# A change to a kernel

A Trainium2 kernel in Tile. Each change is traced through the code before it is run; then its result is given, and at the end why.

## The inputs

From the reference program:

~~~python
D_MODEL = 1024
BATCH = 1
SEQ = 1024
DEPTH = 1
ML_WIDTH = D_MODEL
ML_HEADS = 4
ML_HEAD_DIM = ML_WIDTH // ML_HEADS
ML_CHUNK = 128
CONV_WIDTH = 5
DA_WIDTH = D_MODEL
DA_HEADS = 8
DA_V_DIM = DA_WIDTH // DA_HEADS
DA_QK_DIM = DA_V_DIM // 2
Q_BLOCK = 128
ROPE_THETA = 10000.0
NORM_EPS = 1e-6
SEG_SIZES = (ML_WIDTH,) * 5 + (4 * ML_HEADS,) + (DA_WIDTH,) * 4 + (D_MODEL,) * 2
PROJ_WIDTH = sum(SEG_SIZES)
kernel_name = "hybrid_mlstm_diffattn_gated_block"
_drawn_inputs = setup_inputs
def setup_inputs(seed: int = 0) -> dict:
    key = jax.random.key(seed)
    ks = jax.random.split(key, 14)
    f32 = jnp.float32
    x = jax.random.normal(ks[0], (BATCH, SEQ, D_MODEL), f32)
    positions = (jnp.arange(SEQ, dtype=jnp.int32)[None, :]
                 + jax.random.randint(ks[1], (BATCH, 1), 0, 1024, dtype=jnp.int32))
    norm_g = 1.0 + 0.02 * jax.random.normal(ks[2], (DEPTH, D_MODEL), f32)
    w_in = jax.random.normal(ks[3], (DEPTH, D_MODEL, PROJ_WIDTH), f32) * D_MODEL ** -0.5
    zeros_h = jnp.zeros((ML_HEADS,), f32)
    f_off = jnp.linspace(3.0, 6.0, ML_HEADS, dtype=f32)
    gate_offsets = jnp.stack([zeros_h, f_off, zeros_h, f_off])
    ml_gate_b = 0.1 * jax.random.normal(ks[4], (DEPTH, 4, ML_HEADS), f32) + gate_offsets[None]
    ml_conv_w = jax.random.normal(ks[5], (DEPTH, CONV_WIDTH, 2 * ML_WIDTH), f32) * CONV_WIDTH ** -0.5
    ml_norm_g = 1.0 + 0.02 * jax.random.normal(ks[6], (DEPTH, ML_HEADS, ML_HEAD_DIM), f32)
    da_lambda = 0.1 * jax.random.normal(ks[7], (DEPTH, 4, DA_QK_DIM), f32)
    da_subln_g = 1.0 + 0.02 * jax.random.normal(ks[8], (DEPTH, DA_V_DIM), f32)
    gate_b = 0.02 * jax.random.normal(ks[9], (DEPTH, 2, D_MODEL), f32)
    w_branch_a = jax.random.normal(ks[10], (DEPTH, ML_WIDTH, D_MODEL), f32) * ML_WIDTH ** -0.5
    w_branch_b = jax.random.normal(ks[11], (DEPTH, DA_WIDTH, D_MODEL), f32) * DA_WIDTH ** -0.5
    w_out = jax.random.normal(ks[12], (DEPTH, D_MODEL, D_MODEL), f32) * D_MODEL ** -0.5
    final_g = 1.0 + 0.02 * jax.random.normal(ks[13], (D_MODEL,), f32)
    return {"x": x, "positions": positions, "norm_g": norm_g, "w_in": w_in,
            "ml_gate_b": ml_gate_b, "ml_conv_w": ml_conv_w, "ml_norm_g": ml_norm_g,
            "da_lambda": da_lambda, "da_subln_g": da_subln_g, "gate_b": gate_b,
            "w_branch_a": w_branch_a, "w_branch_b": w_branch_b, "w_out": w_out,
            "final_g": final_g}
def setup_inputs(seed=0):
    import zlib
    import numpy as np
    out = dict(_drawn_inputs(seed))
    spreads = {}
    factors = {'norm_g': 4.497, 'ml_norm_g': 8.0, 'da_subln_g': 8.0, 'gate_b': 8.0, 'final_g': 2.741}
    for name, (base, spread) in spreads.items():
        noise = np.random.default_rng([zlib.crc32(name.encode()), seed]).standard_normal(out[name].shape)
        drawn = base * np.exp(spread * noise) if base else spread * noise
        out[name] = __import__('jax').numpy.asarray(drawn.astype(out[name].dtype))
    for name, factor in factors.items():
        out[name] = (out[name] * factor).astype(out[name].dtype)
    return out
~~~

## The kernel

This version passes the check below. Parts that the changes do not touch are left out, as marked.

~~~python
import numpy as np
import concourse.bass as bass
import concourse.tile as tile
from concourse import mybir
from concourse.masks import make_identity
F32 = mybir.dt.float32
F32R = mybir.dt.float32r
I32 = mybir.dt.int32
AF = mybir.ActivationFunctionType
ALU = mybir.AluOpType
AX = mybir.AxisListType
S = 1024
D = 1024
EPS = 1e-6
NH_A, DH = 4, 256
NH_B = 8
L = 256
NC = S // L
NB = L // 128
LAMBDA_INIT = 0.8 - 0.6 * float(np.exp(-0.0))
OFF = dict(aq=0, ak=1024, av=2048, ao=3072, az=4096, ag=5120, bq=5136, bk=6160, bv=7184, bz=8208, ga=9232, gb=10256)
PI = float(np.pi)
def two_pi_parts():
    full = 2.0 * np.pi
    p1 = np.floor(full * 2.0 ** 9) / 2.0 ** 9
    p2 = np.floor((full - p1) * 2.0 ** 21) / 2.0 ** 21
# ... lines 27 to 33 stand in the diff
           PO=1.7, Wh=0.3, W=2.0, STh=2.1, ST=4.9, th=1.8, t=4.1, aq=9.0, outh=6.6, out=14.0, G=18.9)
class Unit:
    __slots__ = ("cost", "fn", "keys", "tag", "hold", "name", "after", "lane")
    def __init__(self, cost, fn, keys=(), tag=None, hold=0.0, name=None, after=(), lane=0):
        self.cost, self.fn, self.keys = cost, fn, keys
        self.tag, self.hold, self.name, self.after, self.lane = tag, hold, name, after, lane
def wide(t):
    return t.rearrange("p k e -> p (k e)").rearrange("p (k e) -> p k e", e=256)
class Weaver:
    def __init__(self):
        self.now, self.free, self.ends, self.banks, self.out, self.coming = 0.0, {}, {}, {}, [], set()
# ... lines 45 to 61 left out
    def add(self, *units):
        for u in units:
            self.put(u)
    def weave(self, *lists):
        lanes = {}
        for i, un in enumerate(lists):
            total, c = sum(u.cost for u in un) or 1.0, 0.0
            for u in un:
                lanes.setdefault((i, u.lane), []).append((c / total, u))
                c += u.cost
        self.coming = {u.name for un in lists for u in un if u.name}
        heads = list(lanes.values())
        while heads:
            best = min(heads, key=lambda l: (max(self.ready(l[0][1]), self.now), l[0][0]))
            u = best.pop(0)[1]
            self.put(u)
            self.coming.discard(u.name)
            heads = [l for l in heads if l]
class Block:
# ... lines 81 to 86 left out
        self.ml, self.opening = False, True
        for n in ("w1", "w2", "wy", "wr"):
            setattr(self, n, _Late(self, "_" + n))
        self.gc = {}
# ... lines 91 to 94 left out
    def tr(self, out, in_):
        k = in_.shape[0]
        self.t.transpose(out, in_, self.ident[0:k, 0:k])
    def rsqrt(self, pool, ssq, scale, bias, name, bufs=1):
# ... lines 99 to 171 left out
        for seg, i in self.pairs[p]:
# ... lines 173 to 178 left out
        _, p, f = key
# ... lines 180 to 186 left out
        H, Lo = t[:, 0:4], t[:, 4:8]
        lo, hi = slice(0, 4), slice(4, 8)
# ... lines 189 to 216 left out
        T = lambda i: (self.TH[i], self.TL[i])
# ... lines 218 to 306 left out
        last = {}
# ... lines 308 to 310 left out
        nxt = 0
# ... lines 312 to 322 left out
    PIECES = 8
    def proj(self, key, half, done, H=None, name=None):
# ... lines 325 to 328 left out
                box["ps"] = self.psA.tile([128, 512], F32, name="pj", tag="pj", bufs=2)
# ... lines 330 to 338 left out
        un = [Unit(MM * step, lambda i=i: piece(i), (key,)) for i in range(self.PIECES)]
        un[-1].name = name
        return un
    def v_units(self, seg, n, done, after=()):
        box = {}
        def piece(s2, g):
            if g == 0:
                box["ps"] = self.psA.tile([128, 2, 256], F32, name="pj", tag="pj", bufs=2)
            ps = box["ps"]
            i, kh, k0 = g // 4, (g // 2) % 2, 2 * (g % 2)
            wH, wL = (wide(x) for x in self.wt[(seg, n, kh)])
            s = 2 * s2 + i
            c = slice((s % 4) * 128, (s % 4) * 128 + 128)
            for k in range(k0, k0 + 2):
                hH, hL = (x[s // 4][:, 4 * kh + k, c] for x in (self.hH, self.hL))
                for m, (l, r) in enumerate(((hH, wH), (hL, wH), (hH, wL))):
                    self.t.matmul(ps[:, i, :], lhsT=l, rhs=r[:, k, :], start=(kh == 0 and k == 0 and m == 0),
                                  stop=(kh == 1 and k == 3 and m == 2))
            if g == 7:
                done(s2, ps)
        return [Unit(6 * TP, lambda s2=s2, g=g: piece(s2, g), ((seg, n, (g // 2) % 2),), after=after)
                for s2 in range(4) for g in range(8)]
# ... lines 361 to 363 left out
        A, q, cp = self.A, self.a, self.const
# ... lines 365 to 371 left out
        A, q, cp = self.A, self.q, self.const
# ... lines 373 to 383 left out
        ps = self.bank("T")
# ... lines 385 to 388 left out
        v, cp = self.v, self.const
        ps = self.bank("T")
# ... lines 391 to 408 left out
        ssq = pool.tile([128, 1], F32, name="ssqx", bufs=2)
        sq = pool.tile([128, D], F32, name="sq", tag="sq", bufs=2)
        self.a.activation(out=sq, in_=x, func=AF.Square, accum_out=ssq)
        rs = self.rsqrt(pool, ssq, 1.0 / D, EPS, f"rs{i}", bufs=2)
# ... lines 413 to 419 left out
    def first_part(self, pool, j):
        k, i = j % 4, j // 4
        if i == 0:
            self.f[k] = pool.tile([128, D], F32, name="f", tag=f"x{k}").rearrange("p (i s) -> p i s", i=2)
        self.a.mul(self.f[k][:, i], self.xps[j], self.g_in[:, j:j + 1])
    def sums(self, pool, k, half):
        v, p, fb = self.v, self.p, lambda x: x.bitcast(F32)
        f, ps, g = self.f[k], self.xps[k + 4 * half], self.g_in[:, k + 4 * half:k + 4 * half + 1]
# ... lines 428 to 431 left out
        t1, t2 = self.t12[:, 0:512], self.t12[:, 512:1024]
# ... lines 433 to 440 left out
        ps = self.bank("T")
# ... lines 442 to 451 left out
    def lam(self, pool):
        v, a = self.v, self.a
        lp = self.lp
        pr = pool.tile([128, 2, 64], F32, name="pr")
        v.tensor_tensor(out=pr, in0=lp[:, 0::2, :], in1=lp[:, 1::2, :], op=ALU.mult)
        sm = pool.tile([128, 2], F32, name="sm")
        v.tensor_reduce(out=sm, in_=pr, axis=AX.X, op=ALU.add)
        v_e = pool.tile([128, 2], F32, name="v_e")
        a.activation(out=v_e, in_=sm, func=AF.Exp)
        self.nlam = self.const.tile([128, 1], F32, name="nlam")
        v.scalar_tensor_tensor(out=self.nlam, in0=v_e[:, 1:2], scalar=-LAMBDA_INIT, in1=v_e[:, 0:1],
                               op0=ALU.add, op1=ALU.subtract)
    def angles(self, pool):
# ... lines 465 to 467 left out
        ps = self.bank("T")
# ... lines 469 to 471 left out
        t3 = lambda n: pool.tile([128, 8, 32], F32, name=n)
        ang, nh, nl, u = t3("ang"), t3("nh"), t3("nl"), t3("u")
# ... lines 474 to 479 left out
        v.tensor_tensor(out=u, in0=u, in1=nh, op=ALU.subtract)
        v.tensor_scalar(out=nl, in0=u, scalar1=magic, scalar2=None, op0=ALU.add)
        v.tensor_scalar(out=nl, in0=nl, scalar1=-magic, scalar2=None, op0=ALU.add)
        for part in two_pi_parts():
            for n in (nh, nl):
                v.scalar_tensor_tensor(out=ang, in0=n, scalar=-part, in1=ang, op0=ALU.mult, op1=ALU.add)
        lim = float(np.nextafter(np.float32(PI), np.float32(0)))
        v.tensor_scalar(out=ang, in0=ang, scalar1=lim, scalar2=-lim, op0=ALU.min, op1=ALU.max)
# ... lines 488 to 493 stand in the diff
        scol = pool.tile([128, 1], F32, name="scol")
        v.memset(scol, 1.0)
        v.memset(scol[0:64], 0.125)
        self.scol = scol
        self.reps = []
        for i, src in enumerate((cs, sn)):
            rep = pool.tile([128, D], F32, name="rep", tag=f"x{4 + i}").rearrange("p (k a b) -> p k a b", k=8, a=4)
            v.tensor_copy(rep, src.unsqueeze(2).broadcast_to([128, 8, 4, 32]))
            self.reps.append(rep)
    def tables(self, i, g):
        if g == 0:
            t = self.tab.tile([128, S], F32, name=("cosT", "sinT")[i])
            setattr(self, ("cosT", "sinT")[i], t)
        dst = getattr(self, ("cosT", "sinT")[i])
        ps = self.bank("T")
        for k in range(4):
            self.tr(ps[:, k * 128:(k + 1) * 128], self.reps[i][:, 4 * g + k].rearrange("p a b -> p (a b)"))
# ... lines 511 to 521 stand in the diff
            X["used"] += w
            return X["sm"][0:64, X["used"] - w:X["used"]]
        def products(half, part):
            if part == 0:
                X["ps"] = self.psA.tile([128, 512], F32, name="pj", tag="pj", bufs=2)
            if half == 0 and part == 0:
                X["gts"] = self.wpool.tile([128, 8, 128], F32, name="gts", tag="raw").rearrange("p k e -> p (k e)")[0:16]
            ps, w = X["ps"], self.wt[("ag",)][0][:, :, 0:48]
# ... lines 530 to 534 left out
            if part == 1:
                gt = X["gts"][:, half * 512:(half + 1) * 512]
# ... lines 537 to 639 left out
    def gate_units(self, seg, i):
        key = ("w_in", OFF[seg] + 128 * i)
        idx = (0 if seg == "ga" else 8) + i
        def done(half, ps):
            t = self.wpool.tile([128, 512], F32, name="gt", tag="gt")
            self.a.activation(out=t, in_=ps, func=AF.Tanh, scale=0.5, bias=self.gbh[:, idx:idx + 1])
            self.q.dma_start(out=self.tg[seg][i][:, half * 512:(half + 1) * 512], in_=t)
        return sum((self.proj(key, half, lambda ps, half=half: done(half, ps)) for half in range(2)), [])
    def da_proj(self, h, st):
        A, v, a, p, q = self.A, self.v, self.a, self.p, self.q
        w1 = self.w1
# ... lines 651 to 658 left out
        def second(half, pb):
# ... lines 660 to 662 left out
            qH = w1.tile([128, 2, 512], F32R, name="qH", tag="qH", bufs=3)
            qL = w1.tile([128, 2, 512], F32R, name="qL", tag="qL", bufs=3)
            st["q", half] = (qH, qL)
            m = st["m"]
            hl = w1.tile([128, 4, 512], F32R, name="hl", tag="hl", bufs=1)
# ... lines 668 to 686 left out
        qk = []
        for half in range(2):
# ... lines 689 to 691 left out
        for half in range(2):
            z[(half + 1) * self.PIECES - 1].after = ((("G", h - 1, half), LAG["G"]),)
        return qk, z
    def da_v(self, n, sts):
        a, v, w1 = self.a, self.v, self.w1
        def done(s2, ps):
            for i, st in enumerate(sts):
                if s2 == 0:
                    st["v"] = tuple(w1.tile([128, 8, 128], F32R, name=f"v{x}", tag=f"v{x}", bufs=3) for x in "HL")
                vH, vL = (x[:, 2 * s2:2 * s2 + 2, :] for x in st["v"])
                src = ps[:, :, 128 * i:128 * i + 128]
# ... lines 703 to 708 stand in the diff
            if t == 0 and j == 0:
                st["Z"] = w1.tile([128, 2, 8], F32, name="Z", tag="Z", bufs=2)
                st["ms"] = w1.tile([128, 8], F32, name="ms", tag="ms", bufs=2)
                st["att"] = w1.tile([128, S], F32, name="att", tag="att", bufs=1)
            qH, qL = st["q", t // 4]
            c = slice((t % 4) * 128, (t % 4) * 128 + 128)
            Z = st["Z"]
            ps = self.bank("S", (128, S))
            for x, first in ((qH, True), (qL, False)):
# ... lines 718 to 732 left out
        def transposes(t, g):
            pt = st["p", t]
            s = slice((t % 2) * 128, (t % 2) * 128 + 128)
            if t % 2 == 0:
                st["pT", t // 2, g] = (w1.tile([128, 4, 256], F32R, name="pH", tag="pH", bufs=2),
                                       w1.tile([128, 4, 256], F32R, name="pL", tag="pL", bufs=2))
            pH, pL = st["pT", t // 2, g]
            ps = self.bank("T", (128, 4, 128))
            for i in range(4):
                self.tr(ps[:, i, :], pt[:, (4 * g + i) * 128:(4 * g + i + 1) * 128])
            a.copy(pH[:, :, s], ps)
            v.tensor_tensor(out=pL[:, :, s], in0=ps, in1=pH[:, :, s].bitcast(F32), op=ALU.subtract)
        def pv(t2, g):
            vH, vL = st["v"]
            if g == 0:
                st["pv"] = self.bank("PV")
            ps = st["pv"]
            pH, pL = st.pop(("pT", t2, g))
            for i in range(4):
                k = 4 * g + i
                for m, (l, r) in enumerate(((vH, pH), (vH, pL), (vL, pH))):
                    self.t.matmul(ps[:, 0:256], lhsT=l[:, k, :], rhs=r[:, i, :], start=(k == 0 and m == 0), stop=(k == 7 and m == 2))
            if g == 1:
                a.copy(st["att"][:, t2 * 256:(t2 + 1) * 256], ps[:, 0:256])
        def squares(t2):
            pt = self.bank("PV")
# ... lines 759 to 765 left out
            if t2 == 3:
# ... lines 767 to 769 left out
                rs = self.rsqrt(w1, st["ms"], 1.0 / 128.0, zz, "rb")
# ... lines 771 to 775 left out
        def finish():
            rs = st["rs"]
# ... lines 778 to 796 left out
        return dict(
            S=lambda t, j: Unit(4 * MM, lambda: scores(t, j), tag="S", hold=LAG["Sh"], name=("S", h, t, j), after=((("qk", h), LAG["qk"]),)),
            T=lambda t, g: Unit(4 * TP, lambda: transposes(t, g), tag="T", hold=LAG["Th"], name=("T", h, t, g),
                                after=((("S", h, t, 1), LAG["T"]),)),
            PV=lambda t2, g: Unit(12 * TP, lambda: pv(t2, g), tag="PV" if g == 0 else None, hold=LAG["PVh"], name=("PV", h, t2, g),
                                  after=((("T", h, 2 * t2 + 1, g), LAG["PV"]),)),
            M=lambda t2: Unit(2 * TP, lambda: squares(t2), tag="PV", hold=LAG["Mh"], name=("M", h, t2),
                              after=((("PV", h, t2, 1), LAG["M"]), (("z", h if t2 == 3 else -1), 0.0))),
            G=lambda half: Unit(0.0, lambda: scale(half), name=("G", h, half)),
            F=lambda: Unit(TP, finish, tag="PV", hold=LAG["Fh"], after=((("M", h, 3), LAG["F"]),)))
    @staticmethod
    def da_cycle(cur, prev, t):
        before = cur if t > 0 else prev
        un = []
# ... lines 811 to 815 left out
        if prev and t in (4, 5):
            un.append(prev["G"](t - 4))
        own = cur if t >= 3 else prev
        pair = ((t - 1) // 2 - 1) % 4
        if own and t % 2 == 1:
            un += [own["PV"](pair, 0), own["PV"](pair, 1)]
        if before:
            un.append(before["T"]((t - 1) % 8, 0))
        if cur:
            un.append(cur["S"](t, 1))
        if prev and t == 3:
            un.append(prev["F"]())
# ... lines 828 to 861 stand in the diff
        row = lambda c: n * NC + c
        loc = {}
        def prep():
            st["gb"] = []
            for d in range(2):
                t = w2.tile([128, S], F32, name=f"gb{d}", tag=f"gb{d}", bufs=1)
                q.dma_start(out=t, in_=self.gg[d, n * NC:(n + 1) * NC, :].rearrange("(o c) t -> o (c t)", o=1)
                            .broadcast_to([128, S]))
                st["gb"].append(t)
            st["ssq"] = w2.tile([128, 8], F32, name="ssq", tag="ssq", bufs=2)
        def weigh(c, d):
            kH = w2.tile([128, NB, DH], F32R, name="kwH", tag="kwH", bufs=1)
            kL = w2.tile([128, NB, DH], F32R, name="kwL", tag="kwL", bufs=1)
            both = 0 < c < NC - 1
            if both and d == 0:
                pt = loc["kn"][:, c - 1]
            else:
                pt = self.bank("T", (128, NB, DH))
# ... lines 880 to 886 stand in the diff
                a.copy(loc["kn"][:, c - 1], pt)
            for b in range(NB):
                w = gc["ws"][:, row(c), b, d:d + 1]
                a.mul(kH[:, b, :], pt[:, b], w)
                v.scalar_tensor_tensor(out=kL[:, b, :], in0=pt[:, b], scalar=w, in1=kH[:, b, :].bitcast(F32),
                                       op0=ALU.mult, op1=ALU.subtract)
            loc["kw"] = (kH, kL)
        def state(c, d, i):
            vH, vL = st["v"]
            kH, kL = loc["kw"]
# ... lines 897 to 903 stand in the diff
            pairs = []
            for b in range(NB):
                s = c * NB + b
                pairs += [(kH[:, b, k], vH[:, s, :]), (kH[:, b, k], vL[:, s, :]), (kL[:, b, k], vH[:, s, :])]
            self.mm(ps[:, 0:DH + 2], pairs)
            if prev is None:
                v.tensor_copy(C[:, i, :], ps[:, 0:DH + 2])
            else:
                v.scalar_tensor_tensor(out=C[:, i, :], in0=prev[:, i, :], scalar=self.dec[:, d, row(c):row(c) + 1],
                                       in1=ps[:, 0:DH + 2], op0=ALU.mult, op1=ALU.add)
        def split(c):
            for d in range(2):
                if (d, c) in ((0, 0), (1, NC - 1)):
                    continue
                C = loc["C", d, c]
                CH = w2.tile([128, 2, DH + 2], F32R, name=f"CH{d}", tag=f"CH{d}", bufs=1)
                CL = w2.tile([128, 2, DH + 2], F32R, name=f"CL{d}", tag=f"CL{d}", bufs=1)
# ... lines 921 to 941 stand in the diff
                pairs = []
# ... lines 943 to 972 stand in the diff
            al = t2("al")
            v.tensor_tensor(out=al, in0=r, in1=si, op=ALU.mult)
            dw = 1 if b == 0 else 0
            Wc = Ws[dw]
            v.tensor_scalar(out=Wc, in0=Wc, scalar1=r[:, dw:dw + 1], scalar2=None, op0=ALU.mult)
# ... lines 978 to 984 stand in the diff
                v.scalar_tensor_tensor(out=h, in0=inter[:, d, 0:DH], scalar=al[:, d:d + 1], in1=h, op0=ALU.mult, op1=ALU.add)
            loc["W", tt] = Wc
            if b == NB - 1 and c < NC - 1:
                split(c + 1)
        def transposes(tt):
            Wc = loc.pop(("W", tt))
            pt = self.bank("T", (128, 4, 128))
            for i in range(NB):
                self.tr(pt[:, i, :], Wc[:, i * 128:(i + 1) * 128])
            WH = w2.tile([128, NB, 128], F32R, name="WH", tag="WH", bufs=2)
            WL = w2.tile([128, NB, 128], F32R, name="WL", tag="WL", bufs=2)
            a.copy(WH, pt[:, 0:NB])
            v.tensor_tensor(out=WL, in0=pt[:, 0:NB], in1=WH.bitcast(F32), op=ALU.subtract)
            loc["WT", tt] = (WH, WL)
        def pv(tt):
            vH, vL = st["v"]
            WH, WL = loc.pop(("WT", tt))
            s = tt // NB * NB
# ... lines 1003 to 1058 stand in the diff
        h, l = slot("H"), slot("L")
        self.a.copy(h, raw)
        self.v.tensor_tensor(out=l, in0=raw, in1=h.bitcast(F32), op=ALU.subtract)
        return h, l
    def slot(self, which, dt=F32R):
        pool, bufs = {"yb": (self.wy, 16), "mb": (self.wy, 8), "r": (self.wr, 16)}[which]
        return pool.tile([128, S], dt, name="sl_" + which, tag=which, bufs=bufs)
    def mix_units(self, seg, st):
# ... lines 1067 to 1076 left out
        def done(i, half, ps):
            c = slice(half * 512, (half + 1) * 512)
            t, m = st["tg"][:, c], st["m", i][:, c]
            if seg == "gb":
                v.scalar_tensor_tensor(out=m, in0=t, scalar=1.0, in1=ps, op0=ALU.add, op1=ALU.mult)
                return
            v.scalar_tensor_tensor(out=t, in0=t, scalar=1.0, in1=ps, op0=ALU.add, op1=ALU.mult)
            v.tensor_tensor(out=m, in0=m, in1=t, op=ALU.add)
            H, Lo = st["mix", i]
            a.mul(H[:, c], m, 0.5)
            v.scalar_tensor_tensor(out=Lo[:, c], in0=m, scalar=0.5, in1=H[:, c].bitcast(F32), op0=ALU.mult, op1=ALU.subtract)
        w = "w_branch_b" if seg == "gb" else "w_branch_a"
        un = []
# ... lines 1090 to 1096 left out
    def load_wo(self, k, st, which):
        row = self.A["w_out"][0][k * 128:(k + 1) * 128, :]
# ... lines 1099 to 1110 left out
    def out_units(self, st):
# ... lines 1112 to 1119 left out
            st["ssq", t] = self.wy.tile([128, 3], F32, name="ssqo", tag="ssqo", bufs=2)
        cuts = lambda t: (0, 512, 1024) if t < 7 else (0, 512, 768, 1024)
        def piece(t, i, g):
# ... lines 1123 to 1128 left out
                st["ps"] = self.psA.tile([128, 512], F32, name="pj", tag="pj", bufs=2)
# ... lines 1130 to 1136 left out
            x, ssq = st["x", t], st["ssq", t]
            v.tensor_tensor(out=x[:, c], in0=ps, in1=x[:, c], op=ALU.add)
            sq = self.wy.tile([128, D], F32, name="sqo", tag="yraw", bufs=2)
# ... lines 1140 to 1148 left out
            if i == n - 1:
                rs = self.rsqrt(self.wy, ssq[:, i:i + 1], 1.0 / D, st["part"], "ro")
# ... lines 1151 to 1155 left out
        un = [Unit(0.0, begin), Unit(0.0, lambda: load(0))]
# ... lines 1157 to 1160 left out
    def build(self):
# ... lines 1162 to 1171 left out
        def banks(name, **b):
            e = enter(name, "psB", space=bass.MemoryType.PSUM)
            return Unit(0.0, lambda: (setattr(self, "banks", b), e.fn()))
        def leave(*names):
            return Unit(0.0, lambda: [opened.pop(name).__exit__(None, None, None) for name in names])
        do = lambda f, cost=0.0: Unit(cost, f)
        pool = lambda *x, **k: tc.tile_pool(*x, **k)
        with pool(name="const", bufs=1) as self.const, \
                pool(name="dram", bufs=1, space=bass.MemoryType.DRAM) as self.dram, \
                pool(name="psA", bufs=1, space=bass.MemoryType.PSUM) as self.psA, \
                pool(name="wts", bufs=1) as wp, \
                tc.manual_schedule(engines={mybir.EngineType.PE}):
            self.wpool = _Pool(wp, dict(raw=2, wH=3, wL=3, gt=1))
            dt = lambda n: [self.dram.tile([128, S], F32, name=f"{n}{i}") for i in range(8)]
# ... lines 1186 to 1191 stand in the diff
                    self.pairs.append(((seg, 2 * n), (seg, 2 * n + 1)))
                    sinks.append(self.conv_sink(seg, n))
                    self.pairs.append((("ao", 2 * n + i), ("az", 2 * n + i)))
                    sinks.append(self.oz_sink(2 * n + i))
            self.ident = self.const.tile([128, 128], F32, name="ident")
            make_identity(self.nc, self.ident)
            self.mhalf = self.const.tile([128, 8], F32, name="mhalf")
            self.v.memset(self.mhalf, -0.5)
            gq = [("gb", i) for i in range(8)] + [("ga", i) for i in range(8)]
            fill = lambda m: sum((self.gate_units(*gq.pop(0)) for _ in range(m)), [])
            def begin():
# ... lines 1203 to 1206 left out
                keys = [g[0].keys[0] for g in (g0, g1)]
                self.load_x(self.p0, 0)
                self.load_small(self.p0)
                self.load_raw(keys[0])
                self.load_raw(keys[1])
                self.load_rest(self.p0)
                self.load_x(self.p0, 1)
# ... lines 1214 to 1219 stand in the diff
            st3 = {}
            w = Weaver()
            w.add(enter("h", "hpool"), enter("tab", "tab", side="right"), enter("tf", "tf", side="right"),
                  enter("p0", "p0", side="right"), banks("ps0", T=6), do(begin))
            k = self.PIECES
# ... lines 1225 to 1236 stand in the diff
                w.add(*self.pair_units(i, sinks[i]))
            w.add(leave("ps0", "s0", "tf"), enter("w1", "w1", side="right"), banks("ps1", S=2, T=1, PV=1))
            w.banks.update(S=2)
            qk, z = zip(*[self.da_proj(h, sts[h]) for h in range(NH_B)])
            c = len(qk[0]) // 2
            w.add(*qk[0][:c], *z[0], *qk[0][c:], *self.da_v(0, sts[0:2]))
            prev = None
            for h in range(NH_B):
                cur = self.da_parts(h, sts[h])
# ... lines 1246 to 1252 stand in the diff
                    nxt = z[h - 1] + ahead + fill(FILL[h]) + z[h] if h else ahead + fill(FILL[0])
# ... lines 1254 to 1276 stand in the diff
            w.add(do(lambda: setattr(self, "ml", False)), leave("ps2", "w2"), enter("wy", "wy", side="right"))
            yb = lambda x: self.slot("yb")
            loads = [do(lambda k=k: st3.__setitem__(("gb", k), self.load_y(self.yb, k, yb)), 1.0) for k in range(8)]
            w.weave(loads, rest[cut:])
            w.add(leave("h"), enter("wr", "wr"))
            passB = self.mix_units("gb", st3)
            r = lambda x: self.slot("r")
            loads = [do(lambda k=k: st3.__setitem__(("ga", k), self.load_y(self.ya, k, r)), 1.0) for k in range(4)]
            w.add(*passB[:len(passB) // 2])
            w.weave(loads, passB[len(passB) // 2:])
# ... lines 1287 to 1301 left out
        self.pool, self.bufs = pool, bufs
    def tile(self, shape, dt, name=None, tag=None):
        return self.pool.tile(shape, dt, name=name, tag=tag, bufs=self.bufs[tag])
# ... lines 1305 to 1307 left out
    def tile(self, *x, **k):
        return getattr(self.owner, self.attr).tile(*x, **k)
# ... lines 1310 to 1316 left out
    def add(name, a):
        arrays[f"in_{name}_dram"] = a
        args[name] = nc.dram_tensor(f"in_{name}_dram", a.shape, mybir.dt.from_np(a.dtype), kind="ExternalInput").ap()
# ... lines 1320 to 1327 left out
~~~

## The check

Each version is built for the chip and then run in the instruction-level simulator with its race detector on. The run must end, and the outputs must be finite and agree with the reference within bounds. A version can fail by a data race, a semaphore race, a deadlock, NaN or inf, wrong values, a read of memory that it has not written, or a refusal by the build. The simulator fills memory that was never written with NaN and refuses most reads of bytes that still belong to an earlier tile. Tile gives a tile its slot at its first write; tiles of one tag take their slots in the order in which the code first writes them, while other ready work may be reordered; a deadlock over slots is found when the kernel is built.

## Change 1, to the kernel above

~~~diff
--- before.py
+++ after.py
@@ -27,7 +27,7 @@
     p3 = float(np.float32(full - p1 - p2))
     return float(p1), float(p2), p3
 INF = 1.0e9
-FILL = (1, 0, 0, 0, 0, 0, 0, 2, 2, 0, 0, 1, 1, 1, 0)
+FILL = (1, 0, 0, 0, 0, 0, 0, 2)
 MM = 0.214
 TP = 0.109
 LAG = dict(Th=2.2, Sh=3.2, PVh=3.7, Mh=8.1, Fh=5.0, qk=14.0, T=6.8, PV=3.7, M=4.5, F=0.4, TTh=1.9, TT=3.2, POh=1.6,
@@ -488,6 +488,11 @@
         v.tensor_scalar(out=u, in0=ang, scalar1=-1.0, scalar2=None, op0=ALU.mult)
         v.tensor_tensor(out=u, in0=u, in1=ang, op=ALU.max)
         v.tensor_scalar(out=u, in0=u, scalar1=-1.0, scalar2=PI / 2, op0=ALU.mult, op1=ALU.add)
+        self.ang = ang, u
+    def waves(self, pool):
+        v, a = self.v, self.a
+        ang, u = self.ang
+        t3 = lambda n: pool.tile([128, 8, 32], F32, name=n)
         sn, cs = t3("sn"), t3("cs")
         a.activation(out=sn, in_=ang, func=AF.Sin)
         a.activation(out=cs, in_=u, func=AF.Sin)
@@ -511,11 +516,11 @@
         self.v.tensor_scalar(out=dst[:, g * 512:(g + 1) * 512], in0=ps, scalar1=self.scol[:, 0:1], scalar2=None, op0=ALU.mult)
     def ml_gates(self):
         A, v, a, p, q = self.A, self.v, self.a, self.p, self.q
-        cp, pool = self.const, self.w2
+        cp, pool = self.const, self.w1
         X = {}
         def load():
-            X["hm"] = hm = pool.tile([128, 8, DH], F32, name="hm", tag="hm", bufs=1)
-            X["sm"] = sm = pool.tile([128, S], F32, name="gb0", tag="gb0", bufs=1)
+            X["hm"] = hm = pool.tile([128, 8, DH], F32, name="gch", tag="hl", bufs=1)
+            X["sm"] = sm = pool.tile([128, 2, S], F32, name="gsm", tag="kst", bufs=2)[:, 0]
             X["slots"] = [hm[0:64, i, 0:L] for i in range(8)]
             X["used"] = 0
         def small(w):
@@ -703,6 +708,12 @@
                 a.copy(vH, src)
                 v.tensor_tensor(out=vL, in0=src, in1=vH.bitcast(F32), op=ALU.subtract)
         return self.v_units("bv", n, done, ((("PV", 2 * n - 2, 3, 1), 0.0),))
+    def ml_v(self, n):
+        def done(s2, ps):
+            t = self.wpool.tile([128, 512], F32, name="vt", tag="gt").rearrange("p (k e) -> p k e", k=2)
+            self.a.copy(t, ps)
+            self.q.dma_start(out=self.vd[n][:, 2 * s2:2 * s2 + 2, :], in_=t)
+        return self.v_units("av", n, done)
     def da_parts(self, h, st):
         v, a, p, q, w1 = self.v, self.a, self.p, self.q, self.w1
         def scores(t, j):
@@ -828,34 +839,43 @@
         if before:
             un.append(before["T"]((t - 1) % 8, 1))
         return un
-    def ml_proj(self, n, st):
+    def ml_loads(self, n, st):
         v, a, p, q, w2 = self.v, self.a, self.p, self.q, self.w2
-        def qk(seg, i):
-            if i == 0:
-                st[seg] = tuple(w2.tile([128, 2, S], F32R, name=f"{seg}{x}", tag=f"{seg}{x}", bufs=1) for x in "HL")
-            f = w2.tile([128, S], F32, name="kf", tag="kf", bufs=2) if seg == "ak" else \
-                w2.tile([128, S], F32, name="qf", tag="qf", bufs=1)
-            q.dma_start(out=f, in_=self.cd[seg][2 * n + i])
-            st[seg[1] + "f", i] = f
-            H, Lo = st[seg]
-            a.copy(H[:, i, :], f)
-            v.tensor_tensor(out=Lo[:, i, :], in0=f, in1=H[:, i, :].bitcast(F32), op=ALU.subtract)
-        def vv(s2, ps):
-            if s2 == 0:
-                st["v"] = tuple(w2.tile([128, 8, DH + 2], F32R, name=f"v{x}", tag=f"v{x}", bufs=1) for x in "HL")
-                p.memset(st["v"][0][:, :, DH:DH + 2].bitcast(F32), 1.0)
-                p.memset(st["v"][1][:, :, DH:DH + 2].bitcast(F32), 0.0)
-            vH, vL = st["v"]
-            o = lambda x: x[:, 2 * s2:2 * s2 + 2, 0:DH]
-            a.copy(o(vH), ps)
-            v.tensor_tensor(out=o(vL), in0=ps, in1=o(vH).bitcast(F32), op=ALU.subtract)
+        def fetch_k():
+            st["kf"] = [w2.tile([128, S], F32, name="kf", tag="kf", bufs=2) for _ in range(2)]
+            for i in range(2):
+                q.dma_start(out=st["kf"][i], in_=self.cd["ak"][2 * n + i])
+        def fetch_v(half):
+            st["vf"] = w2.tile([128, 4, DH], F32, name="vf", tag="vf", bufs=1)
+            q.dma_start(out=st["vf"], in_=self.vd[n][:, 4 * half:4 * half + 4])
+        def fetch_q():
+            st["qf"] = [w2.tile([128, S], F32, name="qf", tag="gq", bufs=2) for _ in range(2)]
+            for i in range(2):
+                q.dma_start(out=st["qf"][i], in_=self.cd["aq"][2 * n + i])
+        def split_v():
+            st["v"] = vH, vL = tuple(w2.tile([128, 8, DH + 2], F32R, name=f"v{x}", tag=f"v{x}", bufs=1) for x in "HL")
+            p.memset(vH[:, :, DH:DH + 2].bitcast(F32), 1.0)
+            p.memset(vL[:, :, DH:DH + 2].bitcast(F32), 0.0)
+            for s2 in (3, 2, 1, 0):
+                o = lambda x: x[:, 2 * s2:2 * s2 + 2, 0:DH]
+                if s2 == 1:
+                    fetch_v(0)
+                f = st["vf"][:, 2 * (s2 % 2):2 * (s2 % 2) + 2]
+                a.copy(o(vH), f)
+                v.tensor_tensor(out=o(vL), in0=f, in1=o(vH).bitcast(F32), op=ALU.subtract)
+        def split_qk(seg):
+            f = st[seg[1] + "f"]
+            H, Lo = st[seg] = tuple(w2.tile([128, 2, S], F32R, name=f"{seg}{x}", tag=f"{seg}{x}", bufs=1) for x in "HL")
+            for i in range(2):
+                a.copy(H[:, i, :], f[i])
+                v.tensor_tensor(out=Lo[:, i, :], in0=f[i], in1=H[:, i, :].bitcast(F32), op=ALU.subtract)
         def fetch_g():
+            st["g"] = [w2.tile([128, S], F32, name="gA", tag="gq", bufs=2) for _ in range(2)]
             for i in range(2):
-                st["g", i] = w2.tile([128, S], F32, name="gA", tag="gA", bufs=2)
-                q.dma_start(out=st["g", i], in_=self.gd_ml[2 * n + i])
-        un = [Unit(0.0, lambda seg=seg, i=i: qk(seg, i), name=(seg, n)) for seg in ("ak", "aq") for i in range(2)]
-        un += self.v_units("av", n, vv, ((("PO", n - 1, 7), 0.0),))
-        return un, [Unit(0.0, fetch_g)]
+                q.dma_start(out=st["g"][i], in_=self.gd_ml[2 * n + i])
+        do = lambda f, name=None: Unit(0.0, f, name=name)
+        return dict(k=do(fetch_k), vf=do(lambda: fetch_v(1)), q=do(fetch_q), v=do(split_v), sk=do(lambda: split_qk("ak")), sq=do(lambda: split_qk("aq")),
+                    g=do(fetch_g))
     def ml_core(self, n, st):
         v, a, p, q, w2 = self.v, self.a, self.p, self.q, self.w2
         gc = self.gc
@@ -880,7 +900,7 @@
                 for b in range(NB):
                     for i in range(2):
                         s = c * L + b * 128
-                        self.tr(pt[:, b, i * 128:(i + 1) * 128], st["kf", i][:, s:s + 128])
+                        self.tr(pt[:, b, i * 128:(i + 1) * 128], st["kf"][i][:, s:s + 128])
             if both and d == 1:
                 if c == NC - 2:
                     loc["kn"] = w2.tile([128, NC - 2, NB, DH], F32, name="kn", tag="th", bufs=1)
@@ -897,7 +917,8 @@
             to = c + 1 if d == 0 else c - 1
             prev = loc.get(("C", d, c))
             if i == 0:
-                loc["C", d, to] = w2.tile([128, 2, DH + 2], F32, name=f"C{d}", tag=f"C{d}", bufs=2 if d == 0 else 3)
+                loc["C", d, to] = prev if d == 0 and prev is not None else \
+                    w2.tile([128, 2, DH + 2], F32, name=f"C{d}", tag=f"C{d}", bufs=1 if d == 0 else 3)
             C = loc["C", d, to]
             ps = self.bank("T")
             k = slice(i * 128, (i + 1) * 128)
@@ -921,21 +942,42 @@
                 a.copy(CH, C)
                 v.tensor_tensor(out=CL, in0=C, in1=CH.bitcast(F32), op=ALU.subtract)
                 loc["CS", d] = (CH, CL)
-        def t_tile(c, b):
-            tt = c * NB + b
-            if tt == 0:
-                split(0)
-                st["h"] = w2.tile([128, 8, DH], F32, name="hm", tag="hm", bufs=1)
+        def scores(tt):
+            c, b = tt // NB, tt % NB
             ts = slice(tt * 128, tt * 128 + 128)
             qH, qL = st["aq"]
             kH, kL = st["ak"]
-            dirs = [d for d in range(2) if (c > 0 if d == 0 else c < NC - 1)]
             S_ps = self.bank("SS")
             cs = slice(c * L, (c + 1) * L)
             pairs = []
             for i in range(2):
                 pairs += [(qH[:, i, ts], kH[:, i, cs]), (qH[:, i, ts], kL[:, i, cs]), (qL[:, i, ts], kH[:, i, cs])]
             self.mm(S_ps[:, 0:L], pairs)
+            den = w2.tile([128, 2], F32, name="den", tag="den", bufs=3)
+            Ws = []
+            for d in range(2):
+                lo, hi = (0, (b + 1) * 128) if d == 0 else (b * 128, L)
+                W = w2.tile([128, L], F32, name=f"W{d}", tag=f"W{d}", bufs=2)
+                gb, negM = st["gb"][d][:, c * L:(c + 1) * L], gc["negM"][:, row(c), b, d:d + 1]
+                dg, rest = slice(b * 128, (b + 1) * 128), slice((1 - b) * 128, (2 - b) * 128)
+                sg = 1 if d == 0 else -1
+                p.affine_select(out=W[:, dg], in_=gb[:, dg], pattern=[[-sg, 128]], compare_op=ALU.is_ge, fill=-1.0e30, base=0,
+                                channel_multiplier=sg)
+                if hi - lo > 128:
+                    a.activation(out=W[:, rest], in_=gb[:, rest], func=AF.Exp, bias=negM)
+                a.activation(out=W[:, dg], in_=W[:, dg], func=AF.Exp, bias=negM)
+                v.scalar_tensor_tensor(out=W[:, lo:hi], in0=S_ps[:, lo:hi], scalar=1.0 / 64.0, in1=W[:, lo:hi],
+                                       op0=ALU.mult, op1=ALU.mult, accum_out=den[:, d:d + 1])
+                Ws.append(W)
+            loc["S", tt] = (Ws, den)
+        def t_tile(tt):
+            c, b = tt // NB, tt % NB
+            if tt == 0:
+                st["h"] = []
+            st["h"].append(w2.tile([128, DH], F32, name="hm", tag="hm", bufs=9))
+            ts = slice(tt * 128, tt * 128 + 128)
+            qH, qL = st["aq"]
+            dirs = [d for d in range(2) if (c > 0 if d == 0 else c < NC - 1)]
             inter = self.bank("I", (128, 2, 512))
             for d in dirs:
                 CH, CL = loc["CS", d]
@@ -943,30 +985,17 @@
                 for i in range(2):
                     pairs += [(qH[:, i, ts], CH[:, i, :]), (qH[:, i, ts], CL[:, i, :]), (qL[:, i, ts], CH[:, i, :])]
                 self.mm(inter[:, d, 0:DH + 2], pairs)
-            den = w2.tile([128, 2], F32, name="den", tag="den", bufs=2)
-            Ws = []
-            for d in range(2):
-                lo, hi = (0, (b + 1) * 128) if d == 0 else (b * 128, L)
-                W = w2.tile([128, L], F32, name=f"W{d}", tag=f"W{d}", bufs=2)
-                v.tensor_scalar(out=W[:, lo:hi], in0=st["gb"][d][:, c * L + lo:c * L + hi],
-                                scalar1=gc["negM"][:, row(c), b, d:d + 1], scalar2=0.0, op0=ALU.add, op1=ALU.min)
-                a.activation(out=W[:, lo:hi], in_=W[:, lo:hi], func=AF.Exp)
-                dg = W[:, b * 128:(b + 1) * 128]
-                sg = 1 if d == 0 else -1
-                p.affine_select(out=dg, in_=dg, pattern=[[-sg, 128]], compare_op=ALU.is_ge, fill=0.0, base=0,
-                                channel_multiplier=sg)
-                v.scalar_tensor_tensor(out=W[:, lo:hi], in0=S_ps[:, lo:hi], scalar=1.0 / 64.0, in1=W[:, lo:hi],
-                                       op0=ALU.mult, op1=ALU.mult, accum_out=den[:, d:d + 1])
-                Ws.append(W)
+            ds = slice(dirs[0], dirs[-1] + 1)
+            isb = w2.tile([128, 2, DH + 2], F32, name="isb", tag="isb", bufs=2)
+            a.copy(isb[:, ds], inter[:, ds, 0:DH + 2])
+            inter = isb
+            Ws, den = loc.pop(("S", tt))
             si = gc["sint"][:, row(c), b, :]
             t2 = lambda nm: w2.tile([128, 2], F32, name=nm, tag=nm, bufs=2)
-            ds = slice(dirs[0], dirs[-1] + 1)
             qn = t2("qn")
             v.tensor_tensor(out=qn[:, ds], in0=inter[:, ds, DH], in1=si[:, ds], op=ALU.mult)
             v.tensor_tensor(out=den[:, ds], in0=den[:, ds], in1=qn[:, ds], op=ALU.add)
-            ab = t2("ab")
-            v.tensor_scalar(out=ab, in0=den, scalar1=-1.0, scalar2=None, op0=ALU.mult)
-            v.tensor_tensor(out=den, in0=den, in1=ab, op=ALU.max)
+            v.scalar_tensor_tensor(out=den, in0=den, scalar=-1.0, in1=den, op0=ALU.mult, op1=ALU.max)
             v.tensor_tensor(out=den, in0=den, in1=gc["emt"][:, row(c), b, :], op=ALU.max)
             r = t2("rr")
             v.reciprocal(out=r, in_=den)
@@ -978,7 +1007,7 @@
             dg = slice(b * 128, (b + 1) * 128)
             v.scalar_tensor_tensor(out=Wc[:, dg], in0=Ws[1 - dw][:, dg], scalar=r[:, 1 - dw:2 - dw], in1=Wc[:, dg],
                                    op0=ALU.mult, op1=ALU.add)
-            h = st["h"][:, tt, :]
+            h = st["h"][tt]
             d0 = dirs[0]
             a.mul(h, inter[:, d0, 0:DH], al[:, d0:d0 + 1])
             for d in dirs[1:]:
@@ -1003,56 +1032,65 @@
             pairs = [(x[:, i, :], y[:, s + i, 0:DH]) for x, y in ((WH, vH), (WH, vL), (WL, vH)) for i in range(NB)]
             o = self.bank("PO")[:, 0:DH]
             self.mm(o, pairs)
-            h = st["h"][:, tt, :]
+            h = st["h"][tt]
             v.tensor_tensor(out=h, in0=o, in1=h, op=ALU.add)
-            sq = w2.tile([128, DH], F32, name="sqh", tag="sqh", bufs=1)
-            a.activation(out=sq, in_=h, func=AF.Square, accum_out=st["ssq"][:, tt:tt + 1])
+            a.activation(out=o, in_=h, func=AF.Square, accum_out=st["ssq"][:, tt:tt + 1])
             if tt == 7:
                 rs = self.rsqrt(w2, st["ssq"], 1.0 / DH, EPS, "rh")
                 for t in range(8):
-                    a.mul(st["h"][:, t, :], st["h"][:, t, :], rs[:, t:t + 1])
+                    a.mul(st["h"][t], st["h"][t], rs[:, t:t + 1])
         def out(i, half):
             ps = self.bank("T")
             for k in range(4):
-                self.tr(ps[:, k * 128:(k + 1) * 128], st["h"][:, 4 * half + k, i * 128:(i + 1) * 128])
-            g = st["g", i]
+                self.tr(ps[:, k * 128:(k + 1) * 128], st["h"][4 * half + k][:, i * 128:(i + 1) * 128])
+            g = st["g"][i]
             c = slice(half * 512, (half + 1) * 512)
             v.scalar_tensor_tensor(out=g[:, c], in0=ps, scalar=self.mlg[:, 2 * n + i:2 * n + i + 1], in1=g[:, c],
                                    op0=ALU.mult, op1=ALU.mult)
             if half == 1:
                 q.dma_start(out=self.ya[2 * n + i], in_=g)
-        TT = lambda t: Unit(2 * TP, lambda: transposes(t), tag="T", hold=LAG["TTh"], name=("TT", n, t), lane="P",
-                            after=((("t", n, t), LAG["TT"]),))
-        PO = lambda t: Unit(6 * TP, lambda: pv(t), tag="PO", hold=LAG["POh"], name=("PO", n, t), lane="P",
-                            after=((("TT", n, t), LAG["PO"]),))
-        def W_(c, d):
-            kept = d == 0 and 0 < c < NC - 1
-            return Unit(0.0 if kept else 4 * TP, lambda: weigh(c, d), tag=None if kept else "T", hold=LAG["Wh"],
-                        name=("W", n, c, d), lane="W",
-                        after=((("ak", n), LAG["W"]), (("t", n, c * NB - 1 if d == 0 else -1), 0.0)))
-        ST = lambda c, d, i: Unit(6 * TP, lambda: state(c, d, i), tag="T", hold=LAG["STh"], lane="W",
-                                  name=("ST", n, c, d) if i else None, after=((("W", n, c, d), LAG["ST"]),))
-        un = [Unit(0.0, prep)]
-        for c in range(NC - 1, 0, -1):
-            un += [W_(c, 1), ST(c, 1, 0), ST(c, 1, 1)]
-        for tt in range(8):
-            c, b = tt // NB, tt % NB
-            un.append(Unit(18 * TP, lambda c=c, b=b: t_tile(c, b), tag="I", hold=LAG["th"], name=("t", n, tt), lane="t",
-                           after=((("aq", n), LAG["aq"]), (("ST", n, c - 1, 0), LAG["t"]), (("ST", n, c + 1, 1), LAG["t"]),
-                                  (("TT", n, tt - 2), 0.0), (("ST", n, c if b == NB - 1 else -1, 0), 0.0))))
-            fwd = b == 0 and c < NC - 1
-            if tt:
-                un.append(TT(tt - 1))
-            if fwd:
-                un.append(W_(c, 0))
-            if tt:
-                un.append(PO(tt - 1))
-            if fwd:
-                un += [ST(c, 0, 0), ST(c, 0, 1)]
-        tail = [TT(7), PO(7)]
-        late = [Unit(4 * TP, lambda i=i, half=half: out(i, half), tag="T", hold=LAG["outh"], after=((("PO", n, 7), LAG["out"]),))
-                for i in range(2) for half in range(2)]
-        return un, tail, late
+        do = lambda f: Unit(0.0, f)
+        states = lambda c, d: [do(lambda: weigh(c, d))] + [do(lambda i=i: state(c, d, i)) for i in range(2)]
+        return dict(prep=do(prep), states=states, split=do(lambda: split(0)),
+                    S=lambda t: do(lambda: scores(t)), I=lambda t: do(lambda: t_tile(t)),
+                    T=lambda t: do(lambda: transposes(t)), P=lambda t: do(lambda: pv(t)),
+                    out=lambda half: [do(lambda i=i: out(i, half)) for i in range(2)])
+    def ml_units(self, cores, ld, other):
+        un = []
+        for n, x in enumerate(cores):
+            nxt, last = (cores[n + 1], ld[n + 1]) if n + 1 < len(cores) else (None, None)
+            back = cores[n - 1]["out"] if n else None
+            st = [x["states"](c, 1) for c in range(NC - 1, 0, -1)]
+            if n == 0:
+                un += [x["prep"], ld[0]["sk"], ld[0]["v"], ld[0]["sq"], *other(12), *st[0], *other(2)]
+            else:
+                un += st[0][1:] + other(1)
+            un += st[1] + other(1) + [x["S"](0)] + st[2] + other(1) + [x["split"]]
+            for t in range(8):
+                c, b = t // NB, t % NB
+                if t:
+                    un.append(x["T"](t - 1))
+                un.append(x["I"](t))
+                if t == 1 and n:
+                    un += [ld[n - 1]["g"], *back(0), *back(1)]
+                if t == 2 and nxt:
+                    un += [last["k"], last["q"]]
+                if t:
+                    un.append(x["P"](t - 1))
+                if b == 0 and c < NC - 1:
+                    un += x["states"](c, 0)
+                if t < 7:
+                    un.append(x["S"](t + 1))
+                un += other(5 if t < 6 else 1)
+                if t == 6 and nxt:
+                    un += [nxt["prep"], last["vf"], last["sk"]]
+            if nxt:
+                un.append(last["sq"])
+                un += nxt["states"](NC - 1, 1)[:1]
+            un += other(2) + [x["T"](7)] + other(2) + [x["P"](7)]
+            if nxt:
+                un += [last["v"]] + other(1)
+        return un
     def load_y(self, src, i, slot):
         raw = self.wy.tile([128, S], F32, name="yraw", tag="yraw", bufs=2)
         self.q.dma_start(out=raw, in_=src[i])
@@ -1186,6 +1224,7 @@
             self.tg = {"ga": dt("tga"), "gb": dt("tgb")}
             self.ya, self.yb, self.gd_ml = dt("ya"), dt("yb"), dt("gm")
             self.cd = {"aq": dt("cq"), "ak": dt("ck")}
+            self.vd = [self.dram.tile([128, 8, DH], F32, name=f"vd{i}") for i in range(NH_A)]
             self.pairs, sinks, self.praws, self.f = [], [], {}, {}
             for n in range(NH_A):
                 for i, seg in enumerate(("ak", "aq")):
@@ -1214,6 +1253,7 @@
                 self.norm_gain()
                 for i in range(4):
                     self.norm_x(self.p0, i)
+                self.angles(self.p0)
                 self.load_w(keys[0])
             sts = [dict() for _ in range(NH_B)]
             stm = [dict() for _ in range(NH_A)]
@@ -1225,12 +1265,11 @@
             g0, g1, g2, g3 = (fill(1) for _ in range(4))
             w.add(*[do(lambda i=i: self.transpose_block(i), 8 * TP) for i in range(4)])
             w.add(do(lambda: [self.split_h(0, k, self.xps[k]) for k in range(8)]))
-            w.add(do(lambda: [self.first_part(self.p0, j) for j in (0, 1)]))
+            w.add(do(lambda: [self.first_part(self.p0, j) for j in range(8)]))
             w.add(do(lambda: ([self.norm_x(self.p0, i) for i in range(4, 8)], self.params())))
-            w.add(do(lambda: [self.first_part(self.p0, j) for j in (2, 3, 4, 5, 6, 7)]))
             tx = [do(lambda k=k: self.transpose_x(k), 4 * TP) for k in (0, 4, 1, 5, 2, 6, 3, 7)]
             w.add(*g0[:k], *g1[:k], *tx)
-            w.add(*g0[k:], *g1[k:], do(lambda: (self.angles(self.p0), self.lam(self.p0))), *g2)
+            w.add(*g2[:k], *g0[k:], *g1[k:], do(lambda: (self.waves(self.p0), self.lam(self.p0))), *g2[k:])
             w.add(*[do(lambda i=i, g=g: self.tables(i, g), 4 * TP) for i in range(2) for g in range(2)])
             w.add(do(lambda: setattr(self, "opening", False)), leave("p0"), enter("s0", "s0", side="right"), *g3)
             for i in range(len(self.pairs)):
@@ -1246,7 +1285,8 @@
                 main = sum((self.da_cycle(cur, prev, t) for t in range(8)), [])
                 ahead = qk[h + 1] if h + 1 < NH_B else []
                 if h + 1 == NH_B:
-                    nxt = fill(FILL[h]) + z[h]
+                    gl, gmm, late = self.ml_gates()
+                    nxt = gl + fill(1) + gmm + z[h] + fill(FILL[h] - 1)
                 elif h % 2 == 1:
                     nxt = ahead + self.da_v((h + 1) // 2, sts[h + 1:h + 3]) + fill(FILL[h])
                 else:
@@ -1254,23 +1294,18 @@
                 w.weave(main, nxt)
                 prev = cur
             end = sum((self.da_cycle(None, prev, t) for t in range(6)), [])
-            w.weave(end[:-3], fill(FILL[8]))
+            w.weave(end[:-3], self.ml_v(0), late)
             more, c = fill(1), self.PIECES // 2
             w.add(*more[:c], end[-3], *more[c:2 * c], end[-2], *more[2 * c:3 * c], end[-1], *more[3 * c:])
             w.add(leave("ps1", "w1", "tab"))
-            w.add(do(lambda: setattr(self, "ml", True)))
             w.add(enter("w2", "w2", side="right"), banks("ps2", T=2, SS=1, PO=1, I=1))
-            w.banks.update(T=2)
-            gl, gmm, late = self.ml_gates()
-            w.add(*gl, *fill(FILL[9]), *gmm)
-            for n in range(NH_A):
-                pr, oz = self.ml_proj(n, stm[n])
-                core, tail, out = self.ml_core(n, stm[n])
-                if n == 0:
-                    pr = pr + fill(FILL[10])
-                w.weave(late, pr)
-                w.weave(oz + core, fill(FILL[11 + n]))
-                late = tail + out
+            ld = [self.ml_loads(n, stm[n]) for n in range(NH_A)]
+            cores = [self.ml_core(n, stm[n]) for n in range(NH_A)]
+            g, c = fill(1), self.PIECES
+            stream = fill(1) + self.ml_v(1) + g[:c] + self.ml_v(2) + g[c:] + self.ml_v(3) + fill(2)
+            other = lambda n: [stream.pop(0) for _ in range(min(n, len(stream)))]
+            w.add(ld[0]["k"], ld[0]["vf"], ld[0]["q"], *self.ml_units(cores, ld, other), *stream)
+            late = [ld[-1]["g"], *cores[-1]["out"](0), *cores[-1]["out"](1)]
             rest = fill(len(gq))
             cut = len(rest) // 4
             w.weave(late, rest[:cut])
~~~

### Trace

1. Hunks in order.
- `FILL` is cut to 8 entries.
- `angles` is split; `waves` takes the two `Sin` calls, `scol` and `reps`.
- `ml_gates` moves from pool w2 to w1, tags `hl` and `kst`.
- New `ml_v` projects v into the DRAM tiles `self.vd` through tag `gt`.
- `ml_loads` replaces `ml_proj`: tags `kf`, `vf`, `gq`, and v read back from `vd`.
- `ml_core`: `C0` has one buffer, `scores` is separated from `t_tile`, masking comes before Exp, `isb` is new, `hm` becomes nine [128,256] tiles, and Square writes PSUM.
- `ml_units` replaces the woven order by a fixed list that pops from `other`.
- `build` adds `vd`, moves `angles` and `first_part`, drops `ml = True`, and uses w.add for the list.

2. FILL and gate count. `gq` holds 16. Taken: g0..g3 (4), head 0 (1), head 7 one plus `FILL[h] - 1` = 1 (2), `more` (1), `g` (1), the stream's first (1) and its last two (2). That is 12, leaving 4 for `rest`. No pop from an empty list, and each `fill(1)` is nonempty.

3. `angles` and `waves`. `self.ang = ang, u` is set in `begin`, before `waves` reads it. `v`, `a` and `t3` are redefined in `waves`. `reps` are still made before `tables`. The names close. `first_part` for all eight j comes after `split_h(0, k, self.xps[k])` for k in range(8), so every `xps` exists. The contents of tags `x0`..`x3` are set in left-out lines.

4. `ml_gates` in w1. `gch` has 8·256·4 = 8192 bytes and `hl` has 4·512·4 = 8192, so the slot size holds. It waits for `hl`, whose projection users for head 7 were woven during head 6. `sm` takes a `kst` slot; the other users of `kst` are left out. The gate arithmetic is left out too. `late` is woven before `leave("ps1", "w1", "tab")`, so its pool is open.

5. Masking before Exp. For d=0, b=0: lo..hi = 0..128, only `dg`. For d=0, b=1: rest = 0..128, dg = 128..256, together 0..256. For d=1, b=0: rest = 128..256. For d=1, b=1: only dg = 128..256. Every column that the later product reads in `W[:, lo:hi]` is written. Masked entries are -1e30, whose Exp is 0, so the loss of `min 0.0` touches only unmasked entries. GpSimd reads `gb` and writes W in SBUF, which it may do. `Square` with `out=o` writes F32 to PSUM from ScalarE, a legal 4-byte write.

6. Could `hm` with nine slots lock up? Head 1's tile 0 takes the ninth; tile 1 needs head 0's tile 0, released by `back(0)`, which comes after `I(1)` in the list. The only instructions held are the `a.mul(h, ...)` and its followers. The PE transposes of `back` depend on older h tiles, on T banks and on nothing from that write, and I(1)'s bank is freed by `a.copy(isb...)`. No cycle is visible, since ScalarE is not under the manual schedule.

7. Tag `gq`, two slots. Order is q(0), q(1) at t=2 of head 0, g(0) at t=1 of head 1, q(2) at t=2. `sq` of head 1 is listed at the end of head 0, so it frees the pair for g(0); `out` ends g(0) before q(2). It closes. W tiles with two buffers: `S(t+1)` follows `T(t-1)`, which drops the tile it replaces.

8. Who writes `vd[n]` before `fetch_v(1)` reads `vd[n][:, 4:8]`? Head 0 is safe: `self.ml_v(0)` is woven whole before the w2 phase, and `ld[0]["vf"]` comes after it. Heads 1 to 3 depend on how far `other` has popped.

9. Stream positions. A `fill(1)` is two halves of `PIECES = 8`, or 16 units. `v_units` gives 4·8 = 32, and `done` runs only when `g == 7`. So indices 0..15 are gate units, 16..47 are ml_v(1), 48..55 g[:8], 56..87 ml_v(2), 88..95 g[8:], 96..127 ml_v(3), 128..159 the last two gates. The unit that writes `vd[1][:, 6:8]` (s2=3, g=7) is index 47.

10. Pops in head 0 up to `last["vf"]`. `other(12)` gives 12 and `other(2)` 14. The two `other(1)` around `S(0)` and `st[2]` give 16. NC is 4, so `st` has three lists and nothing more is popped. t=0..5 pop five each: 21, 26, 31, 36, 41, 46. At t=6, `other(5 if t < 6 else 1)` pops one: 47. Immediately after, `if t == 6 and nxt` appends `last["vf"]`. Indices 0..46 are out; index 47 is not. It appears only at t=7.

11. Does a later line repair that order? `w.add` calls `self.put(u)` in list order; put's body is left out, but the printed call hands it units one at a time in that order. `fetch_v(1)` therefore names `vd[1][:, 4:8]` before `done(3, ps)` names `vd[1][:, 6:8]`. Tile's dependency tracking would make the later store wait for the earlier load, not the reverse. Slots 4 and 5 (s2=2) are written by index 39, but 6 and 7 are not written by anything else; each `vd` tile is separate. `split_v` then starts at s2=3, taking `st["vf"][:, 2:4]`, exactly the missing half.

12. The other heads. Head 0 ends with t=7 (48), 2 and 2 (52), 1 (53). Head 1: 54, 55, 56, then 86 after t=5 and 87 at t=6; ml_v(2) ends at index 87, so again one unit is missing. Head 2 reaches 127 with ml_v(3) ending at 127. The same shortfall occurs three times. `fetch_v(0)`, issued in `split_v` after more pops, is in order.

13. Remaining places. `C0` with one buffer updates in place, element by element, with `split(c)` reading before the next state by program order. `self.ml` is never True now; its readers are left out.

14. Weighing: the certain fault is the read-back of `vd[1][:, 6:8]` before its only write, on every schedule, since it follows from emission order. It is expected to surface as a read of DRAM never written; the NaN there would otherwise spread into head 1's v. Forecast: failure by reading unwritten memory.

Verdict before the run: it reads memory that it has not written, or goes out of bounds (chance of passing: 5 in 100).

### Result

The version produced NaN or inf.

~~~text
NonfiniteError: vd1_125 has 65536 nan elements, 50%
~~~

## Trying a fix

Steps 10 to 12 already found this fault. `vd1_125` is `vd[1]`; `fetch_v(1)` reads 128·4·256 = 131072 elements, and the missing s2=3 store covers 128·2·256 = 65536, the message's 50%. Heads 2 and 3 share the slip.

~~~diff
--- before.py
+++ after.py
@@ -1084,7 +1084,7 @@
                 un += other(5 if t < 6 else 1)
                 if t == 6 and nxt:
-                    un += [nxt["prep"], last["vf"], last["sk"]]
+                    un += [nxt["prep"], last["sk"]]
             if nxt:
-                un.append(last["sq"])
+                un += [last["vf"], last["sq"]]
                 un += nxt["states"](NC - 1, 1)[:1]
             un += other(2) + [x["T"](7)] + other(2) + [x["P"](7)]
~~~

After the `other(1)` of t=7 the pops stand at 48, 88 and 128, so indices 47, 87 and 127 are out before each `last["vf"]`. The margin is exactly zero units, but the counts are fixed. The load still precedes `split_v`, its slot of tag `vf` is long free, and the PE order is unchanged. What remains is a second fault in rewritten code that the NaN hid, such as the gates or the masking. Chance of passing: 88 in 100.

The patched version passed the check.

The simulator run confirms that the patch cures the fault; the patched version was not run on a chip. All three loads now follow their last stores in the trace. It gives up the `t == 6` placement of `last["vf"]`. By the count, an opening `other(13)` would serve too. No unit is spare.

## Why change 1 failed

Tile takes dependencies from trace order, so a DRAM load waits only for stores traced before it. Before the change `vv` split v from PSUM straight into `st["v"]`; there was no DRAM copy to read early, and `w.weave(late, pr)` handed over all of those units before the head's core.

A chip would be harmed too (not run): the load would take whatever bytes that DRAM held, and wrong v would enter head 1.

The trace in hindsight. Steps 9 to 12 decided it, and their recounts hold.

One expectation missed. Step 14's "expected to surface as a read of DRAM never written" names the cause, but the result is the NaN found in `vd1`, not a refused access.

Steps 4 and 13 rested partly on left-out lines (the other `kst` users, the gate arithmetic, the readers of `self.ml`). Step 11 leaned on the unseen body of `put`, which the message's count supports. The patched version keeps `hm`, `gq`, `C0` and the masking as traced and passes, so those doubts close for the simulator.

To carry over. When producer units are popped from a shared list by count and a consumer is placed at a fixed point, count the pops to that point and compare them with the index of the producer's last store to the bytes that the consumer reads, for every head. Tile orders a load after a store only if the store was traced first.
